# A change to a kernel

A Trainium2 kernel in Tile. Each change is traced through the code before it is run; then its result is given, and at the end why.

## The inputs

From the reference program:

~~~python
D_MODEL = 1024
BATCH = 1
SEQ = 1024
DEPTH = 1
DA_HEADS = 8
DA_HEAD_DIM = 64
DA_V_DIM = 2 * DA_HEAD_DIM
DA_QK_WIDTH = 2 * DA_HEADS * DA_HEAD_DIM
DA_WIDTH = DA_HEADS * DA_V_DIM
GLA_HEADS = 4
GLA_K_DIM = 128
GLA_V_DIM = 256
GLA_QK_WIDTH = GLA_HEADS * GLA_K_DIM
GLA_WIDTH = GLA_HEADS * GLA_V_DIM
GLA_GATE_RANK = 16
GLA_GATE_NORMALIZER = 16.0
GLA_CHUNK = 64
MIX_WIDTH = DA_WIDTH + GLA_WIDTH
Q_BLOCK = 128
NORM_EPS = 1e-6
IN_SPLITS = (DA_QK_WIDTH, DA_QK_WIDTH, DA_WIDTH, DA_WIDTH,
             GLA_QK_WIDTH, GLA_QK_WIDTH, GLA_WIDTH, GLA_WIDTH, GLA_GATE_RANK)
IN_WIDTH = sum(IN_SPLITS)
kernel_name = "hymba_diffattn_gla_sandwich"
_drawn_inputs = setup_inputs
def setup_inputs(seed: int = 0) -> dict:
    key = jax.random.key(seed)
    ks = jax.random.split(key, 14)
    f32 = jnp.float32
    L = DEPTH
    return {
        "x": jax.random.normal(ks[0], (BATCH, SEQ, D_MODEL), f32),
        "pre_norm_g": 1.0 + 0.02 * jax.random.normal(ks[1], (L, D_MODEL), f32),
        "post_norm_g": 1.0 + 0.02 * jax.random.normal(ks[2], (L, D_MODEL), f32),
        "w_in": jax.random.normal(ks[3], (L, D_MODEL, IN_WIDTH), f32) * D_MODEL ** -0.5,
        "w_gk_up": jax.random.normal(ks[4], (L, GLA_GATE_RANK, GLA_QK_WIDTH), f32) * GLA_GATE_RANK ** -0.5,
        "b_gk": 0.01 * jax.random.normal(ks[5], (L, GLA_QK_WIDTH), f32),
        "lambda_q1": 0.1 * jax.random.normal(ks[6], (L, DA_HEAD_DIM), f32),
        "lambda_k1": 0.1 * jax.random.normal(ks[7], (L, DA_HEAD_DIM), f32),
        "lambda_q2": 0.1 * jax.random.normal(ks[8], (L, DA_HEAD_DIM), f32),
        "lambda_k2": 0.1 * jax.random.normal(ks[9], (L, DA_HEAD_DIM), f32),
        "attn_subln_g": 1.0 + 0.02 * jax.random.normal(ks[10], (L, DA_V_DIM), f32),
        "gla_norm_g": 1.0 + 0.02 * jax.random.normal(ks[11], (L, GLA_V_DIM), f32),
        "w_out": jax.random.normal(ks[12], (L, MIX_WIDTH, D_MODEL), f32) * MIX_WIDTH ** -0.5,
    }
def setup_inputs(seed=0):
    import zlib
    import numpy as np
    out = dict(_drawn_inputs(seed))
    spreads = {}
    factors = {'post_norm_g': 3.944,
     'b_gk': 8.0,
     'lambda_q1': 4.685,
     'lambda_k2': 8.0,
     'attn_subln_g': 5.6,
     'gla_norm_g': 5.111}
    for name, (base, spread) in spreads.items():
        noise = np.random.default_rng([zlib.crc32(name.encode()), seed]).standard_normal(out[name].shape)
        drawn = base * np.exp(spread * noise) if base else spread * noise
        out[name] = __import__('jax').numpy.asarray(drawn.astype(out[name].dtype))
    for name, factor in factors.items():
        out[name] = (out[name] * factor).astype(out[name].dtype)
    return out
~~~

## The kernel

This version passes the check below. Parts that the changes do not touch are left out, as marked.

~~~python
from contextlib import ExitStack
import concourse.bass as bass
import concourse.tile as tile
from concourse import mybir
from concourse.masks import make_identity
from concourse._compat import with_exitstack
F32 = mybir.dt.float32
F32R = mybir.dt.float32r
AF = mybir.ActivationFunctionType
ALU = mybir.AluOpType
PSUM = bass.MemoryType.PSUM
P = 128
S = 1024
D = 1024
NT = S // P
KT = D // P
HB = 4
DA_HEADS = 8
GLA_HEADS = 4
EPS = 1e-6
BIG = 1e30
LAM_INIT = 0.2
QA, KA, VA, GA, QB, KB, VB, GB, GKL = 0, 1024, 2048, 3072, 4096, 4608, 5120, 6144, 7168
GK_RANK = 16
QSCALE = 128.0 ** -0.5
# ... lines 26 to 43 left out
):
    nc = tc.nc
    act, dve, pool, pe, sp = nc.scalar, nc.vector, nc.gpsimd, nc.tensor, nc.sync
    def fp(t):
        return t.bitcast(F32)
    def cols(half):
        return slice(half * 512, half * 512 + 512)
    const = ctx.enter_context(tc.tile_pool(name="const", bufs=1))
    pre_g = const.tile([P, KT], F32, name="pre_g")
    ident = const.tile([P, P], F32, name="ident")
    make_identity(nc, ident)
    eps_t = const.tile([P, 1], F32, name="eps_t")
    pool.memset(eps_t, EPS)
    ones = const.tile([P, P], F32R, name="ones")
    pool.memset(fp(ones), 1.0)
    NZ = 512
    maskt = const.tile([P, NZ + P], F32, name="maskt")
# ... lines 61 to 65 left out
    dsteps = [const.tile([P, NT], F32, name=f"dstep{g}") for g in range(GLA_HEADS)]
    bgk = const.tile([P, GLA_HEADS], F32, name="bgk")
    sub_g = const.tile([P, 1], F32, name="sub_g")
    gla_g = const.tile([P, 2], F32, name="gla_g")
    lam = const.tile([P, 1], F32, name="lam")
    lams = const.tile([P, 2], F32, name="lams")
# ... lines 72 to 79 left out
    gg_d = [tc.dram_tile([2, P, S], F32, name=f"gg{g}_d") for g in range(GLA_HEADS)]
    mixd = tc.dram_tile([2 * D, S], F32, name="mixd")
    yd = [[tc.dram_tile([P, 512], F32, name=f"y{st}{dh}_d") for dh in range(2)] for st in range(NT)]
    psum = ctx.enter_context(tc.tile_pool(name="psum", bufs=1, space=PSUM))
    def bank(i, shape, name):
        return psum.tile(shape, F32, tag=f"b{i}", name=name)
    free = list(range(8))
    def take_bank(shape, name):
        i = free.pop(0)
        return bank(i, shape, name), i
    def mm(*a, **k):
        tc.keep_in_program_order(pe.matmul(*a, **k))
    def tr(dst, src):
        tc.keep_in_program_order(pe.transpose(dst, src, ident))
    hw = ctx.enter_context(tc.tile_pool(name="hw", bufs=1, side="right", reuse_waits="tile"))
    hpool_cm = tc.tile_pool(name="hpool", bufs=1, side="right")
    hpool = hpool_cm.__enter__()
    H = {}
    def block(n):
        if n not in H:
            H[n] = [
                (hw if n in ("h11", "h12") else hpool).tile(
                    [P, HB, 512], F32R, tag=f"{n}_{part}", name=f"{n}_{part}"
                )
                for part in ("hi", "lo")
            ]
        return H[n]
    for n in ("h11", "h12"):
        block(n)
    kp = ctx.enter_context(tc.tile_pool(name="kp", bufs=1))
    ap_cm = tc.tile_pool(name="ap", bufs=1)
    ap = ap_cm.__enter__()
    def t2k(tag, bufs, name, dt=F32, shape=(P, 512)):
        return ap.tile(list(shape), dt, tag=tag, name=name, bufs=bufs)
    def t_c(name):
        return t2k("c", 4, name)
    def t_st(name, dt=F32):
        return t2k("st", 4, name, dt)
    pairs = [("VB", g, VB + 256 * g) for g in range(4)]
    pairs += [("QB", 0, QB), ("KB", 0, KB), ("GB", 0, GB), ("GB", 1, GB + 256)]
    pairs += [("QB", 2, QB + 256), ("KB", 2, KB + 256), ("GB", 2, GB + 512), ("GB", 3, GB + 768)]
    for h in range(0, DA_HEADS, 2):
        if h == DA_HEADS - 2:
            pairs += [("GA", g, GA + g * P) for g in range(0, DA_HEADS, 2)]
        pairs += [("VA", h, VA + h * P), ("KA", h, KA + h * P), ("QA", h, QA + h * P)]
    raws = {}
    def load_raw(p):
        if p < len(pairs) and p not in raws:
            c0 = pairs[p][2]
            raws[p] = []
            for kh in range(2):
                r = ap.tile([P, HB, 256], F32, tag="raw", name="w_raw", bufs=4)
                rows = slice(kh * 512, kh * 512 + 512)
                sp.dma_start(r, w_in[0, rows, c0 : c0 + 256].rearrange("(k p) c -> p k c", p=P))
                raws[p].append(r)
    EARLY = 4
    order = [(0, 1), (1, 1), (0, 2), (1, 2), (2, 1), (3, 1), (2, 2), (3, 2), (0, 4), (1, 4)]
    n_early = len(order)
    y, z = len(pairs) - 2, len(pairs) - 1
    for p in range(y):
        for n in (1, 2, 5, 6, 4, 7):
# ... lines 141 to 147 left out
    LEAD = 8
    ts, ws, early = {}, {}, {}
    def load_early(p):
        c0 = pairs[p][2]
        r = kp.tile([P, 2, HB, P], F32, tag=f"ks{p % 2}", name="w_early")
        for kh in range(2):
            rows = slice(kh * 512, kh * 512 + 512)
            sp.dma_start(r[:, kh], w_in[0, rows, c0 : c0 + P].rearrange("(k p) c -> p k c", p=P))
        early[p] = r
    def prepare(i):
# ... lines 158 to 162 left out
        else:
# ... lines 164 to 169 left out
            def t(tag, n_bufs, a, b):
                r = ap.tile([P, HB, P], F32, tag=tag, name=tag, bufs=n_bufs)
                dve.tensor_tensor(r, a, b, ALU.subtract)
                return r
            if n == 5:
                src = ts[p] = t("t1", 2, b12, b11)
            elif n == 6:
                src = ts[p]
                dve.tensor_tensor(src, b22, src, ALU.subtract)
            elif n == 4 and i < n_early:
                src = t("t3", 1, b12, b11)
                dve.tensor_tensor(src, b22, src, ALU.subtract)
                dve.tensor_tensor(src, b21, src, ALU.subtract)
            elif n == 4:
                src = ts.pop(p)
                dve.tensor_tensor(src, b21, src, ALU.subtract)
            elif n == 7:
                src = t("t3", 1, b22, b12)
            else:
                src = {1: b11, 2: b21, 3: b22}[n]
        w = ap.tile([P, 2, HB, P], F32R, tag="ring", name="w", bufs=NRING)
        act.copy(w[:, 0], src)
        dve.tensor_tensor(w[:, 1], src, fp(w[:, 0]), ALU.subtract)
        ws[i] = w
    LEFT = {1: "h11", 2: "h12", 3: "s4", 4: "h22", 5: "s1", 6: "s2", 7: "s3"}
    NRING = 5
    def multiply(i, ps, start):
        hi, lo = H[LEFT[order[i][1]]]
        w = ws.pop(i)
        for j, (a, b) in enumerate(((0, hi), (1, hi), (0, lo))):
            for k in range(HB):
                mm(
                    ps, w[:, a, k, :], b[:, k, :],
                    start=(start and j == 0 and k == 0), stop=(j == 2 and k == HB - 1),
                    skip_group_check=not start,
                )
    later = []
    def after(steps, fn):
        later.append([steps, fn])
    def tick():
        for item in list(later):
            item[0] -= 1
            if item[0] <= 0:
                later.remove(item)
                item[1]()
    def turned(c, sink):
        def go():
            pt, i = take_bank([P, 4, P], "vtr")
            for j in range(4):
                tr(pt[:, j, :], c[:, j * P : (j + 1) * P])
            sink(pt)
            free.append(i)
        after(3 if made[0] < 16 else 2, go)
    decs = {}
    def take(kind, n, half, unit, c):
        cs = cols(half)
        if kind in ("QA", "KA"):
            h = n + unit
            st = ap.tile([P, 2, 512], F32R, tag="st", name="qk_st", bufs=2)
            scale = -0.125 if kind == "QA" else 1.0
            act.activation(st[:, 0], c, AF.Copy, scale=scale)
            dve.scalar_tensor_tensor(st[:, 1], c, scale, fp(st[:, 0]), ALU.mult, ALU.subtract)
            d = qk_d["q" if kind == "QA" else "k"][h]
            for m in range(2):
                rows = slice(64 * m, 64 * m + 64)
                sp.dma_start(d[m, :, :, cs].rearrange("t p s -> p t s"), fp(st[rows]))
        elif kind == "VA":
            def sink(pt):
                st = ap.tile([P, 2, 4, P], F32R, tag="st", name="v_st", bufs=2)
                act.copy(st[:, 0], pt)
                dve.tensor_tensor(st[:, 1], pt, fp(st[:, 0]), ALU.subtract)
                for t in range(2):
                    sp.dma_start(v_d[n + unit][t, :, half * 4 : half * 4 + 4, :], fp(st[:, t]))
            turned(c, sink)
        elif kind == "VB":
            def sink(pt):
                st = ap.tile([P, 4, P], F32, tag="st", name="gv_st", bufs=2)
                act.copy(st, pt)
                sp.dma_start(gv_d[n][unit, :, half * 4 : half * 4 + 4, :], st)
            turned(c, sink)
        elif kind in ("GA", "GB"):
            g = ap.tile([P, 512], F32, tag="st", name="g_st", bufs=2)
# ... lines 252 to 257 left out
        elif kind == "QB":
            g = n + unit
            e_q, _ = decs[g]
            q = ap.tile([P, 2, 512], F32, tag="st", name="gq_st", bufs=2)
# ... lines 262 to 269 left out
        else:
            g = n + unit
            k = ap.tile([P, 512], F32, tag="st", name="gk_st", bufs=2)
# ... lines 273 to 275 left out
    def step(i):
        p, n = order[i]
        kind, m, _ = pairs[p]
        def snap(k, ps):
            b[k] = t_c("s") if k == "s3" and p >= len(pairs) - 2 else t2k("s", 2, "s")
            act.copy(b[k], ps)
# ... lines 282 to 285 left out
        ps = b[name]
        multiply(i, ps, n not in (6, 7, 3))
        def done(half, unit, p0, p1):
            c = t_c("c")
            dve.tensor_tensor(c, p0, p1, ALU.add)
            take(kind, m, half, unit, c)
        if n == 1:
# ... lines 293 to 296 left out
        elif n == 6:
            snap("s2", ps)
        elif n == 7:
            snap("s3", ps)
# ... lines 301 to 304 left out
        elif n == 3:
            done(0, 1, ps, b["s2"])
            free.append(b["iz"])
        tick()
    dec_n = [0]
    def t_dec(name):
        dec_n[0] += 1
        return kp.tile([P, S], F32, tag=("k0", "k1", "q0", "q1")[dec_n[0] % 4], name=name)
    xs, x2 = [], []
    def load_x(st):
        if st < 4:
            if st % 2 == 0:
                tag = ("s3_hi", "s3_lo")[st // 2]
                x2.append(hpool.tile([P, 2, D], F32, tag=tag, name="x2"))
            xt = x2[-1][:, st % 2, :]
        else:
            xt = t_dec("xt")
        sp.dma_start(xt, x[0, st * P : (st + 1) * P, :])
        xs.append(xt)
    def norm_x(*sts):
        n = len(sts)
        ssq = const.tile([P, 4, 4], F32, tag="ssq", name="ssq", bufs=2)
        for i, st in enumerate(sts):
            junk = hpool.tile([P, D], F32, tag=("s2_hi", "s2_lo")[st % 2], name="junk")
            act.activation(junk, xs[st], AF.Square, scale=D**-0.5, accum_out=ssq[:, 0, i : i + 1])
        rstd(nc, ssq[:, :, :n], eps_t)
        for i, st in enumerate(sts):
            pool.tensor_scalar(xs[st], xs[st], ssq[:, 1, i : i + 1], 1.0, ALU.mult, ALU.mult)
    for st in range(4):
        load_x(st)
    sp.dma_start(pre_g, pre_norm_g[0].rearrange("(k p) -> p k", p=P))
    load_raw(0)
    load_x(4)
# ... lines 338 to 343 left out
    wl = const.tile([P, KT, GK_RANK], F32, name="wl")
    sp.dma_start(wl, w_in[0, :, GKL : GKL + GK_RANK].rearrange("(k p) c -> p k c", p=P))
    norm_x(0)
    norm_x(1)
    norm_x(2)
    norm_x(3)
    def put(ps, k, dst, j):
        hi, lo = dst
        act.activation(hi[:, j], ps, AF.Copy, scale=pre_g[:, k : k + 1])
        dve.scalar_tensor_tensor(
            lo[:, j], ps, pre_g[:, k : k + 1], fp(hi[:, j]), ALU.mult, ALU.subtract
        )
    f1 = [hpool.tile([P, HB, 512], F32, tag=f"s4_{n}", name=f"f1{n}") for n in ("hi", "lo")]
    def first(h):
        ps = [take_bank([P, 512], "xT") for _ in range(HB)]
        for i in range(4):
            for j in range(HB):
                k = h * HB + j
                tr(ps[j][0][:, i * P : (i + 1) * P], xs[i][:, k * P : (k + 1) * P])
        hi, lo = H[("h11", "h12")[h]]
        for j in range(HB):
            put(ps[j][0], h * HB + j, (hi, lo), j)
            free.append(ps[j][1])
            pool.tensor_tensor(f1[h][:, j], fp(hi[:, j]), fp(lo[:, j]), ALU.add)
    def parts(n, j, f):
        hi, lo = block(n)
        act.copy(hi[:, j], f)
        dve.tensor_tensor(lo[:, j], f, fp(hi[:, j]), ALU.subtract)
    def blocks(j):
        pss = []
        for k in (j, j + HB):
            ps, i = take_bank([P, 512], "xT")
            for n in range(4):
                tr(ps[:, n * P : (n + 1) * P], xs[4 + n][:, k * P : (k + 1) * P])
            pss.append(ps)
            free.append(i)
        k = j + HB
        h21 = t_c("h21")
        act.activation(h21, pss[0], AF.Copy, scale=pre_g[:, j : j + 1])
        put(pss[1], k, block("h22"), j)
        s1 = t_c("s1")
        dve.scalar_tensor_tensor(s1, pss[1], pre_g[:, k : k + 1], h21, ALU.mult, ALU.add)
        parts("s1", j, s1)
        h11 = f1[0][:, j]
        dve.tensor_tensor(h21, h11, h21, ALU.subtract)
        dve.tensor_tensor(h11, s1, h11, ALU.subtract)
        parts("s2", j, h11)
        parts("s3", j, h21)
    made = [0]
    fill = []
    def go(n):
        for _ in range(n):
            i = made[0]
            if i == len(order):
                return
            made[0] = i + 1
            for a in range(4):
                prepare(i + a)
            step(i)
            if fill and next(fill[0], 0) == 0:
                fill.pop(0)
# ... lines 405 to 415 left out
    s4 = [kp.tile([P, 2, 512], F32, tag=f"k{i}", name="s4") for i in range(2)]
# ... lines 417 to 420 left out
    gkl = kp.tile([P, S], F32R, tag="ks0", name="gkl")
    ku = kp.tile([P, 2, 512], F32R, tag="ks1", name="ku")
    up, keep = ku[:, 0], fp(ku)[:, 1]
    def low_rank():
        R = GK_RANK
        pool.memset(keep, 1.0)
        pool.memset(keep.rearrange("p (c i) -> p c i", i=64)[:, :, 0:1], 0.0)
        gk_up = t_c("gk_up")[:R]
        sp.dma_start(gk_up, w_gk_up[0])
        wl2 = kp.tile([P, KT + HB, 64], F32R, tag="q0", name="wl2")
        wd = const.tile([P, HB, R], F32, name="wd")
        pool.memset(fp(wl2), 0.0)
        dve.tensor_tensor(wd, wl[:, HB:], wl[:, :HB], ALU.subtract)
        for dst, src in ((wl2[:, :KT], wl), (wl2[:, KT:], wd)):
            dve.tensor_copy(dst[:, :, :R], src)
            dve.tensor_tensor(dst[:, :, 32 : 32 + R], src, fp(dst[:, :, :R]), ALU.subtract)
        pool.memset(fp(gkl), 0.0)
        pool.memset(fp(up), 0.0)
        dve.tensor_copy(up[0:R], gk_up)
        dve.tensor_copy(up[32 : 32 + R], gk_up)
        dve.tensor_tensor(up[64 : 64 + R], gk_up, fp(up[0:R]), ALU.subtract)
        dve.tensor_tensor(up[96 : 96 + R], gk_up, fp(up[0:R]), ALU.subtract)
        go(2)
        for half in range(2):
            cs = cols(half)
            ps, i = take_bank([P, 512], "gkl_ps")
            terms = ((0, "h11"), (HB, "h12")) if half == 0 else ((0, "s1"), (KT, "h22"))
            for part in range(2):
                for o, n in terms:
                    for k in range(HB):
                        mm(
                            ps[:64], wl2[:, o + k, :], H[n][part][:, k, :],
                            start=(part == 0 and o == 0 and k == 0),
                            stop=(part == 1 and o != 0 and k == HB - 1),
                        )
            free.append(i)
            low = t_c("low")[:R]
            act.copy(low, ps[32 : 32 + R])
            dve.tensor_tensor(low, low, ps[:R], ALU.add)
            dve.tensor_copy(gkl[0:R, cs], low)
            dve.tensor_copy(gkl[64 : 64 + R, cs], low)
            dve.tensor_tensor(gkl[32 : 32 + R, cs], low, fp(gkl[0:R, cs]), ALU.subtract)
            dve.tensor_tensor(gkl[96 : 96 + R, cs], low, fp(gkl[0:R, cs]), ALU.subtract)
            go(1)
    def decay(g):
        b, t = t_dec("b"), t_dec("t")
        for half in range(2):
            cs = cols(half)
            ps, i = take_bank([P, 512], "gk")
            mm(ps, up[:, g * P : (g + 1) * P], gkl[:, cs], start=True, stop=True)
            act.activation(t[:, cs], ps, AF.Abs, bias=bgk[:, g : g + 1])
            dve.tensor_scalar(b[:, cs], ps, bgk[:, g : g + 1], 0.0, ALU.add, ALU.min)
            free.append(i)
        act.activation(t, t, AF.Exp, scale=-1.0)
        act.activation(t, t, AF.Ln, bias=1.0)
        dve.tensor_tensor(t, b, t, ALU.subtract)
        for half in range(2):
            cs = cols(half)
            dve.tensor_tensor_scan(b[:, cs], keep, t[:, cs], 0.0, ALU.mult, ALU.add)
        b4 = b.rearrange("p (n c i) -> p n c i", c=2, i=64)
        dstep = dsteps[g]
        last = const.tile([P, NT, 2], F32, tag="last", name="last", bufs=2)
# ... lines 483 to 489 left out
        act.activation(dstep, dstep, AF.Exp, scale=1.0 / 16)
        act.activation(t, b, AF.Exp, scale=-1.0 / 16)
        act.activation(b, b, AF.Exp, scale=1.0 / 16)
# ... lines 493 to 517 left out
    def mean_square(os, tile):
        sq = tile("sq")
        act.activation(sq, os[0], AF.Square)
        for o in os[1:]:
            sq2 = tile("sq")
            act.activation(sq2, o, AF.Square)
            dve.tensor_tensor(sq, sq, sq2, ALU.add)
        return sq
    def gla(g):
        u = None
        for half in range(2):
            cs = cols(half)
            kq = kp.tile([P, 2, 512], F32, tag="q0", name="kq")
            v = kp.tile([P, 2, 4, P], F32, tag="k0", name="gv")
            qd = kp.tile([P, 512], F32, tag="q1", name="gqd")
            gates = kp.tile([P, 2, 512], F32, tag="ks1", name="gg")
# ... lines 534 to 540 left out
            o = kp.tile([P, 2, 512], F32, tag="ks0", name="go")
            an = kp.tile([P, 2, 4, P], F32, tag="k1", name="gan")
# ... lines 543 to 561 left out
            for m in range(2):
# ... lines 563 to 571 left out
                for i in range(min(2, NT - 1 - n)):
                    u1, u = u, ap.tile([P, 256], F32, tag="gu", name="gu", bufs=4)
# ... lines 574 to 597 left out
            hl = kp.tile([P, 2, 512], F32R, tag="k1", name="sq_hl")
# ... lines 599 to 610 left out
            for t in range(2):
# ... lines 612 to 615 left out
                e = D + g * 256 + t * P
                sp.dma_start(mixd[e : e + P, cs], o[:, t])
            yield
    def chain(*streams):
        for st in streams:
            yield from st
    def load_qk(h, n, half):
        if h % 2 and half == 0 and n != "q":
            t = smps[0].tile([P, 2, 512], F32R, tag=f"{n}0", name=f"{n}0")
        else:
            t = kp.tile([P, 2, 512], F32R, tag=f"{n}{half}", name=f"{n}{half}")
        for m in range(2):
            d = qk_d["q" if n == "q" else "k"][h][m, :, :, cols(half)]
            if n != "ks":
                sp.dma_start(fp(t[:, m]), d.rearrange("t p s -> (t p) s"))
            else:
                for i in range(2):
                    sp.dma_start(fp(t[64 * i : 64 * i + 64, m]), d[1 - i])
        qk[h, n, half] = t
    qk, smps = {}, []
    go(order.index((10, 5)) - made[0])
    fill.append(chain(*(gla(g) for g in range(GLA_HEADS))))
    go(len(order) - made[0] - LEAD)
    for _ in fill[0] if fill else ():
        pass
    fill.clear()
    for n in ("q", "k", "ks"):
        load_qk(0, n, 1)
        if n != "q":
            load_qk(0, n, 0)
    load_qk(0, "q", 0)
    E, wo, wo_pair = D // P, {}, {}
    wo_raw = [hpool.tile([P, 2, D], F32, tag=f"s1_{n}", name="wo_raw") for n in ("hi", "lo")]
    for i in range(4):
        e = E + i
        sp.dma_start(wo_raw[i // 2][:, i % 2], w_out[0, e * P : (e + 1) * P, :])
    def first_weights(e):
        i = e % 8 // 2
        if e % 2 == 0:
            wo_pair[i] = [
                hw.tile([P, 2, D], F32R, tag=f"{('h11', 'h12')[i]}_{n}", name=f"wo_{n}")
                for n in ("hi", "lo")
            ]
        return [t[:, e % 2] for t in wo_pair[i]]
    def split(dst, src):
        hi, lo = dst
        return act.copy(hi, src), dve.tensor_tensor(lo, src, fp(hi), ALU.subtract)
    go(LEAD - 5)
    for i in range(4):
        wo[E + i] = first_weights(E + i)
        split(wo[E + i], wo_raw[i // 2][:, i % 2])
        go(1)
    go(1)
    for _ in range(4):
        tick()
    ap_cm.__exit__(None, None, None)
    hpool_cm.__exit__(None, None, None)
    order_b = list(free)
    assert len(order_b) == 8
    SC, TR, PO, Y = order_b[:3], order_b[3:5], order_b[5], order_b[6:]
    def merge(*streams):
        now = [st[0] for st in streams]
        live = [iter(st[3]) for st in streams]
        until = [None] * len(streams)
        while any(live):
            ready = [i for i, it in enumerate(live) if it and (until[i] is None or until[i]())]
            i = min(ready, key=lambda i: now[i])
            now[i] = max(now[i], min(now[k] for k in ready))
            c = next(live[i], None)
            until[i] = None
            if c is None:
                live[i] = None
            elif callable(c):
                until[i] = c
            else:
                begin, end, cost, _ = streams[i]
                now[i] += c * (end - begin) / cost
    smp_cm = tc.tile_pool(name="sm", bufs=1, reuse_waits="tile")
    smp = smp_cm.__enter__()
    smps.append(smp)
    pp = ctx.enter_context(tc.tile_pool(name="pp", bufs=1, side="right", reuse_waits="tile"))
    stored, last_mix = [], {}
    def parts_of(n):
        return [(0, max(n, 256))] if n <= 512 else [(0, 512), (512, max(n, 768))]
    def load_v(h):
        v = [smp.tile([P, NT, P], F32R, tag=f"v{t}", name=f"v{t}", bufs=2) for t in range(2)]
        for t in range(2):
            sp.dma_start(fp(v[t]), v_d[h][t])
        return v
    n_sc, n_tr = [0], [0]
    def sc_bank(name, shape):
        n_sc[0] += 1
        return bank(SC[n_sc[0] % 3], shape, name)
    def tr_bank(name, shape):
        n_tr[0] += 1
        return bank(TR[n_tr[0] % 2], shape, name)
    w, used = {}, set()
    def scores(h, qb):
        n = (qb + 1) * P
        qc = slice(qb % 4 * P, qb % 4 * P + P)
        st = smp.tile([P, 6], F32, tag="stt", name="stt", bufs=4)
        p0 = pp.tile([P, n], F32, tag=f"p0_{qb}", name="p0", bufs=1)
        p1 = smp.tile([P, S], F32, tag="p1", name="p1", bufs=2)
        for m, p in enumerate((p0, p1)):
            q = qk[h, "q", qb // 4][:, m, qc]
            parts = parts_of(n)
            for i, (a, b) in enumerate(parts):
                sc = sc_bank("sc", [P, 512])
                for j, name in enumerate(("k", "ks")):
                    for half in range(2):
                        lo, hi = max(a, half * 512), min(b, half * 512 + 512)
                        if lo < hi:
                            mm(
                                sc[:, lo - a : hi - a], q,
                                qk[h, name, half][:, m, lo - half * 512 : hi - half * 512],
                                start=(j == 0), stop=(j == 1),
                            )
                e = min(b, n)
                last = i == len(parts) - 1
                dve.tensor_tensor_reduce(
                    p[:, a:e], sc[:, : e - a],
                    maskt[:, NZ + P - (e - a) :] if last else maskt[:, : e - a],
                    1.0, 3e38 if i == 0 else st[:, 4 + m : 5 + m], ALU.add, ALU.min,
                    st[:, m : m + 1] if last else st[:, 4 + m : 5 + m],
                )
                c = 0.08 + (e - a) / 512 * 0.56
                if last:
                    act.activation(
                        p[:, :n], p[:, :n], AF.Exp, bias=st[:, m : m + 1], scale=-1.0,
                        accum_out=st[:, 2 + m : 3 + m],
                    )
                if last and m:
                    dve.reciprocal(st[:, 4:6], st[:, 2:4])
                    pool.tensor_scalar(
                        p1[:, :n], p1[:, :n], st[:, 5:6], lam, ALU.mult, ALU.mult
                    )
                    dve.scalar_tensor_tensor(
                        p0[:, :n], p0[:, :n], st[:, 4:5], p1[:, :n], ALU.mult, ALU.subtract
                    )
                    w[h, qb] = p0
                    c += 0.25 + n / 1024 * 1.4
                yield c
    def all_scores():
        for h in range(DA_HEADS):
            for qb in range(NT - 1, -1, -1):
                if qb % 2 and h:
                    yield lambda h=h, qb=qb: (h - 1, qb // 2) in used
                yield from scores(h, qb)
                if qb == 4 and h + 1 < DA_HEADS:
                    for n in ("q", "k", "ks"):
                        load_qk(h + 1, n, 1)
                    for n in ("k", "ks"):
                        load_qk(h + 1, n, 0)
            if h + 1 < DA_HEADS:
                load_qk(h + 1, "q", 0)
    def values(h, j, v, o):
        yield lambda: (h, 2 * j) in w
        po = bank(PO, [P, 256], "po")
        def turn(g):
            n = 512 if g < j else 384
            pt = tr_bank("wtr", [P, 512])
            for c in range(0, n, P):
                t, i = (c // 256, c % 256 // P) if c < 256 or g < j else (1, 1)
                kt = 2 * g + t
                tr(pt[:, c : c + P], w[h, 2 * j + i][:, kt * P : (kt + 1) * P])
            hi = smp.tile([P, 512], F32R, tag="wt_hi", name="wt_hi", bufs=3)
            lo = smp.tile([P, 512], F32R, tag="wt_lo", name="wt_lo", bufs=3)
            act.copy(hi[:, :n], pt[:, :n])
            dve.tensor_tensor(lo[:, :n], pt[:, :n], fp(hi[:, :n]), ALU.subtract)
            return hi, lo
        def times(g, wt):
            hi, lo = wt
            for t in range(2):
                kt = 2 * g + t
                end = kt == 2 * j + 1
                ns = 256 if not end else P
                for i, (a, b) in enumerate(((v[0], hi), (v[1], hi), (v[0], lo))):
                    mm(
                        po[:, 256 - ns :], a[:, kt, :], b[:, 256 * t : 256 * t + ns],
                        start=(kt == 0 and i == 0), stop=(kt >= 2 * j and i == 2),
                        skip_group_check=end,
                    )
        ready = []
        for g in range(j + 1):
            ready.append((g, turn(g)))
            if g == j:
                used.add((h, j))
            yield 0.5
            if len(ready) > 1:
                times(*ready.pop(0))
                yield 0.5
        if j == 0:
            yield 0.5
        times(*ready.pop(0))
        act.copy(o[:, j % 2 * 256 : j % 2 * 256 + 256], po)
        yield 0.5
    def attn_norm(h, half, o):
        if h < DA_HEADS - 1:
            gate = smp.tile([P, 512], F32, tag="gate", name="gate", bufs=2)
        else:
            gate = kp.tile([P, 512], F32, tag=("q1", "k1")[half], name="gate")
        sp.dma_start(gate, g_d[h][:, cols(half)])
        sq = smp.tile([P, 512], F32, tag="r", name="sq", bufs=1)
        act.activation(sq, o, AF.Square)
        hl = smp.tile([P, 2, 512], F32R, tag="sq_hl", name="sq_hl", bufs=1)
# ... lines 821 to 828 left out
        r = smp.tile([P, 512], F32, tag="r", name="r", bufs=1)
        act.activation(r, ms, AF.Ln, bias=eps_t, scale=1.0 / P)
        act.activation(r, r, AF.Exp, scale=-0.5)
# ... lines 832 to 839 left out
    def mingle(a, b):
        a, b = iter(a), iter(b)
        for c in a:
            yield c
            if callable(c):
                continue
            c = next(b, None)
            if c is not None:
                yield c
        yield from b
    def all_values():
        carry = iter(())
        nxt = load_v(0)
        for h in range(DA_HEADS):
            v = nxt
            o = [smp.tile([P, 512], F32, tag="o", name="o", bufs=3) for _ in range(2)]
            yield from mingle(values(h, 3, v, o[1]), carry)
            if h + 1 < DA_HEADS:
                nxt = load_v(h + 1)
            yield from values(h, 2, v, o[1])
            yield from mingle(
                chain(values(h, 1, v, o[0]), values(h, 0, v, o[0])), attn_norm(h, 1, o[1])
            )
            carry = attn_norm(h, 0, o[0])
        yield next(carry)
        yield lambda: (ENDS[2], 0) in ps_d
        early_ends()
        yield from carry
    wop = ctx.enter_context(tc.tile_pool(name="wop", bufs=1, side="right", reuse_waits="tile"))
    md = mixd.rearrange("(e p) s -> p e s", p=P)
    def pin(first, ins):
        if first:
            tc.keep_in_program_order(ins)
    def load_weights(e):
        raw = wop.tile([P, D], F32, tag="m_raw", name="wo_raw", bufs=3)
        sp.dma_start(raw, w_out[0, e * P : (e + 1) * P, :])
        return raw
    def out_weights(e, raw=None):
        raw = load_weights(e) if raw is None else raw
        if e % 8 < 4:
            wo[e] = first_weights(e)
        else:
            wo[e] = [wop.tile([P, D], F32R, tag=f"wo_{n}{e % 8}", name="wo") for n in ("hi", "lo")]
        for ins in split(wo[e], raw):
            pin(e >= E, ins)
    def load_mix(st, e, n, pool_d=None):
        rows = slice(st * P, (st + 1) * P)
        if pool_d:
            raw = pool_d.tile([P, 4, P], F32, tag="m_raw", name="m_raw", bufs=4)
        else:
            raw = wop.tile([P, 8, P], F32, tag="m_raw", name="m_raw", bufs=3)
        sp.dma_start(raw[:, :n, :], md[:, e : e + n, rows])
        return raw
    def mix_part(st, e, n, raw=None, pool_d=None):
        raw = load_mix(st, e, n, pool_d) if raw is None else raw
        if pool_d:
            hi, lo = (
                pool_d.tile([P, 4, P], F32R, tag=f"m_{p}", name=f"m_{p}", bufs=4) for p in ("hi", "lo")
            )
        else:
            hi = wop.tile([P, 8, P], F32R, tag="m_hi", name="m_hi", bufs=2)
            lo = wop.tile([P, 8, P], F32R, tag="m_lo", name="m_lo", bufs=2)
        pin(pool_d or n == 8 and st == 0, act.copy(hi[:, :n, :], raw[:, :n, :]))
        pin(
            n == 8 and st == 0,
            dve.tensor_tensor(lo[:, :n, :], raw[:, :n, :], fp(hi[:, :n, :]), ALU.subtract),
        )
        return hi, lo
    def last_part(st, part):
        src = last_mix[st // 4][:, st % 4 * P : st % 4 * P + P]
        hi, lo = part
        pin(True, act.copy(hi[:, 3, :], src))
        dve.tensor_tensor(lo[:, 3, :], src, fp(hi[:, 3, :]), ALU.subtract)
    def times(ps, part, e0, dh, e, last):
        mh, ml = part
        hi, lo = wo[e]
        for i, (a, b) in enumerate(((mh, hi), (ml, hi), (mh, lo))):
            mm(
                ps, a[:, e - e0, :], b[:, cols(dh)],
                start=(e == e0 and i == 0), stop=(e == last and i == 2),
            )
    def y_bank(st, dh, name):
        return bank(Y[dh], [P, 512], name)
    def y_tile(ps):
        y = smp.tile([P, 512], F32, tag="yst", name="yst", bufs=2)
        act.copy(y, ps)
        return y
    def out_early():
        raws = [load_mix(0, E, 8), load_weights(E + 4), load_weights(E + 5)]
        yield 4.0
        part = mix_part(0, E, 8, raws.pop(0))
        raws.append(load_weights(E + 6))
        yield 1.4
        ps = [y_bank(0, dh, "ypart") for dh in range(2)]
        for e in range(E, E + 8):
            if E + 2 <= e < E + 6:
                out_weights(e + 2, raws.pop(0))
            if e == E + 2:
                raws.append(load_weights(E + 7))
            elif e == E + 6:
                nxt = mix_part(1, E, 8)
            yield 1.0
            for dh in range(2):
                times(ps[dh], part, E, dh, e, E + 7)
            yield 1.0
        for dh in range(2):
            sp.dma_start(yd[0][dh], y_tile(ps[dh]))
        for st in range(1, NT):
            part, nxt = nxt, mix_part(st + 1, E, 8) if st + 1 < NT else None
            if st <= NT - LAST:
                rows = slice(ENDS[st - 1] * P, ENDS[st - 1] * P + P)
                sp.dma_start(out[0, rows, :], x[0, rows, :])
            if st < NT - 1:
                for dh in range(2):
                    ps = y_bank(st, dh, "ypart")
                    for e in range(E, E + 8):
                        times(ps, part, E, dh, e, E + 7)
                        yield 0.69
                    sp.dma_start(yd[st][dh], y_tile(ps))
        ps = [y_bank(NT - 1, dh, "ypart") for dh in range(2)]
        raws = [load_weights(0), load_weights(1)]
        for e in range(E, E + 8):
            for dh in range(2):
                times(ps[dh], part, E, dh, e, E + 7)
                yield 0.69
            if E < e < E + 5:
                out_weights(e - E - 1, raws.pop(0))
            if E < e < E + 3:
                raws.append(load_weights(e - E + 1))
        for dh in range(2):
            sp.dma_start(yd[NT - 1][dh], y_tile(ps[dh]))
        yield lambda: len(stored) >= 8
        nxt = mix_part(0, 0, 4)
        yield 0.7
        for st in range(NT):
            part, nxt = nxt, mix_part(st + 1, 0, 4) if st + 1 < NT else None
            if st < 4:
                out_weights(4 + st)
            for dh in range(2):
                ps = y_bank(st, dh, "ypart")
                for e in range(4):
                    times(ps, part, 0, dh, e, 3)
                    yield 0.69
                pool.dma_start(yd[st][dh], y_tile(ps), accum_op=ALU.add)
        yield lambda: len(stored) >= 2 * (DA_HEADS - 1) - 1
        mix_pair(0)
        for n, st in enumerate(ENDS[:2]):
            for dh in range(2):
                yp = smp.tile([P, 512], F32, tag="yst", name="yp", bufs=2)
                sp.dma_start(yp, yd[st][dh])
                seed(st, dh, (Y, SC)[n][dh], yp)
            yield 0.7
        for st in ENDS[:2]:
            for dh in range(2):
# ... lines 994 to 996 left out
            if st == ENDS[0]:
                mix_pair(2)
                yp = smp.tile([P, 512], F32, tag="yst", name="yp", bufs=2)
                sp.dma_start(yp, yd[ENDS[2]][0])
                seed(ENDS[2], 0, SC[2], yp)
    def mix_pair(n):
        raw, hi, lo = (
            wop.tile([P, 2, 4, P], F32 if t == "m_raw" else F32R, tag=t, name=t, bufs=b)
            for t, b in (("m_raw", 3), ("m_hi", 2), ("m_lo", 2))
        )
        for i, st in enumerate(ENDS[n : n + 2]):
            sp.dma_start(raw[:, i, :3], md[:, 4:7, st * P : st * P + P])
            parts_d[st] = hi[:, i], lo[:, i]
        act.copy(hi[:, :, :3], raw[:, :, :3])
        dve.tensor_tensor(lo[:, :, :3], raw[:, :, :3], fp(hi[:, :, :3]), ALU.subtract)
    def early_ends():
        for e in range(4, 7):
            last_times(ENDS[2], 0, parts_d[ENDS[2]], e)
        for st in ENDS[:2]:
            last_part(st, parts_d[st])
            for dh in range(2):
                last_times(st, dh, parts_d[st], 7)
        open_bank(PO)
    parts_d, ps_d = {}, {}
    opened = dict.fromkeys(Y)
    LAST, ENDS = 2, [4, 5, 6, 7, 0, 1, 2, 3]
    def open_bank(b):
        if b not in opened:
            opened[b] = bank(b, [P, 512], "yps")
            mm(opened[b], ones, wo[4][0][:, :512], start=True, stop=True)
    def seed(st, dh, b, yp):
        open_bank(b)
        ps = ps_d[st, dh] = opened.pop(b, None) or bank(b, [P, 512], "yps")
        opened[b] = None
        pin(b not in Y, act.copy(ps, yp))
    def last_times(st, dh, part, e):
        mh, ml = part
        hi, lo = wo[e]
        for i, (a, b) in enumerate(((mh, hi), (ml, hi), (mh, lo))):
            mm(
                ps_d[st, dh], a[:, e - 4, :], b[:, cols(dh)],
                start=False, stop=(e == 7 and i == 2), skip_group_check=True,
            )
    T = 8 * 36.0
    LAG = 21.0
    s_cost = sum(
        2 * sum(0.08 + (min(b, n) - a) / 512 * 0.56 for a, b in parts_of(n)) + 0.25 + n / 1024 * 1.4
        for n in range(P, S + 1, P)
    )
    merge(
        [0.0, T, DA_HEADS * s_cost, all_scores()],
        [LAG, T + LAG, DA_HEADS * 10.5, all_values()],
        [4.0, T + LAG, 5.4 + 16.0 + 14 * 5.52 + 0.7 + 16 * 2.76 + 11.8, out_early()],
    )
    smp_cm.__exit__(None, None, None)
    fin = ctx.enter_context(tc.tile_pool(name="fin", bufs=3, reuse_waits="tile"))
    post_g = fin.tile([P, D], F32, name="post_g", bufs=1)
    sp.dma_start(post_g, post_norm_g[0:1, :].to_broadcast([P, D]))
    banks = [Y[0], Y[1], SC[0], SC[1], SC[2], PO, TR[0], TR[1]]
    raws_d, yps, xts = {}, {}, {}
    def fetch(n):
        if n >= NT:
            return
        st = ENDS[n]
        if n > 3:
            raws_d[n] = load_mix(st, 4, 3, fin)
        if n > 1:
            yps[n] = [fin.tile([P, 512], F32, name="yp", bufs=6) for _ in range(2)]
            for dh in range(int(n == 2), 2):
                sp.dma_start(yps[n][dh], yd[st][dh])
        if n >= NT - LAST:
            xts[n] = fin.tile([P, D], F32, name="xt", bufs=2)
            sp.dma_start(xts[n], x[0, st * P : st * P + P, :])
    def prime(n):
        if n < 2 or n >= NT:
            return
        st = ENDS[n]
        if n > 3:
            parts_d[st] = mix_part(st, 4, 3, raws_d[n], fin)
        last_part(st, parts_d[st])
        for dh in range(int(n == 2), 2):
            seed(st, dh, banks[(2 * n + dh) % 8], yps[n][dh])
    def finish(n):
        st = ENDS[n]
        rows = slice(st * P, (st + 1) * P)
        y = fin.tile([P, D], F32, name="y")
        ssq = fin.tile([P, 4, 1], F32, name="ssq")
        for dh in range(2):
            for e in range((8, 8, 7 - 3 * dh)[n] if n < 3 else 4, 8):
                last_times(st, dh, parts_d[st], e)
            junk = fin.tile([P, 512], F32, name="junk", bufs=2)
# ... lines 1088 to 1113 left out
def rstd(nc, t, eps_t):
    nc.scalar.activation(t[:, 1], t[:, 0], AF.Ln, bias=eps_t)
    nc.scalar.activation(t[:, 1], t[:, 1], AF.Exp, scale=-0.5)
    nc.vector.tensor_tensor(t[:, 2], t[:, 1], t[:, 1], ALU.mult)
    nc.vector.scalar_tensor_tensor(t[:, 2], t[:, 0], EPS, t[:, 2], ALU.add, ALU.mult)
    nc.vector.tensor_scalar(t[:, 2], t[:, 2], -0.5, 1.5, ALU.mult, ALU.add)
    nc.vector.tensor_tensor(t[:, 1], t[:, 1], t[:, 2], ALU.mult)
_INS = [
# ... lines 1122 to 1124 left out
_TC = {"schedule_with_timeline_sim": True}
_OUTS = [((1, 1024, 1024), "float32")]
def kernel(**inputs):
# ... lines 1128 to 1134 left out
    for name in _INS:
        a = _np.ascontiguousarray(inputs[name])
        arrays[f"in_{name}_dram"] = a
        args.append(nc.dram_tensor(f"in_{name}_dram", a.shape, _mybir.dt.from_np(a.dtype), kind="ExternalInput").ap())
    for i, (shape, dtype) in enumerate(_OUTS):
        dt = _mybir.dt.from_np(_np.dtype(dtype))
        args.append(nc.dram_tensor(f"out_{i}_dram", shape, dt, kind="ExternalOutput").ap())
# ... lines 1142 to 1147 left out
~~~

## The check

Each version is built for the chip and then run in the instruction-level simulator with its race detector on. The run must end, and the outputs must be finite and agree with the reference within bounds. A version can fail by a data race, a semaphore race, a deadlock, NaN or inf, wrong values, a read of memory that it has not written, or a refusal by the build. The simulator fills memory that was never written with NaN and refuses most reads of bytes that still belong to an earlier tile. Tile gives a tile its slot at its first write; tiles of one tag take their slots in the order in which the code first writes them, while other ready work may be reordered; a deadlock over slots is found when the kernel is built.

## Change 1, to the kernel above

~~~diff
--- before.py
+++ after.py
@@ -97,13 +97,20 @@
     H = {}
     def block(n):
         if n not in H:
+            pool_h, pieces = (hw, 2) if n in ("h11", "h12", "s2") else (hpool, 1)
             H[n] = [
-                (hw if n in ("h11", "h12") else hpool).tile(
-                    [P, HB, 512], F32R, tag=f"{n}_{part}", name=f"{n}_{part}"
-                )
+                [
+                    pool_h.tile(
+                        [P, HB // pieces, 512], F32R, tag=f"{n}_{part}{i}", name=f"{n}_{part}"
+                    )
+                    for i in range(pieces)
+                ]
                 for part in ("hi", "lo")
             ]
         return H[n]
+    def at(part, j):
+        per = HB // len(part)
+        return part[j // per][:, j % per]
     for n in ("h11", "h12"):
         block(n)
     kp = ctx.enter_context(tc.tile_pool(name="kp", bufs=1))
@@ -199,7 +206,7 @@
         for j, (a, b) in enumerate(((0, hi), (1, hi), (0, lo))):
             for k in range(HB):
                 mm(
-                    ps, w[:, a, k, :], b[:, k, :],
+                    ps, w[:, a, k, :], at(b, k),
                     start=(start and j == 0 and k == 0), stop=(j == 2 and k == HB - 1),
                     skip_group_check=not start,
                 )
@@ -314,7 +321,7 @@
     def load_x(st):
         if st < 4:
             if st % 2 == 0:
-                tag = ("s3_hi", "s3_lo")[st // 2]
+                tag = ("s3_hi0", "s3_lo0")[st // 2]
                 x2.append(hpool.tile([P, 2, D], F32, tag=tag, name="x2"))
             xt = x2[-1][:, st % 2, :]
         else:
@@ -325,7 +332,7 @@
         n = len(sts)
         ssq = const.tile([P, 4, 4], F32, tag="ssq", name="ssq", bufs=2)
         for i, st in enumerate(sts):
-            junk = hpool.tile([P, D], F32, tag=("s2_hi", "s2_lo")[st % 2], name="junk")
+            junk = hw.tile([P, D], F32, tag=("s2_hi0", "s2_lo0")[st % 2], name="junk")
             act.activation(junk, xs[st], AF.Square, scale=D**-0.5, accum_out=ssq[:, 0, i : i + 1])
         rstd(nc, ssq[:, :, :n], eps_t)
         for i, st in enumerate(sts):
@@ -349,11 +356,11 @@
     norm_x(3)
     def put(ps, k, dst, j):
         hi, lo = dst
-        act.activation(hi[:, j], ps, AF.Copy, scale=pre_g[:, k : k + 1])
+        act.activation(at(hi, j), ps, AF.Copy, scale=pre_g[:, k : k + 1])
         dve.scalar_tensor_tensor(
-            lo[:, j], ps, pre_g[:, k : k + 1], fp(hi[:, j]), ALU.mult, ALU.subtract
+            at(lo, j), ps, pre_g[:, k : k + 1], fp(at(hi, j)), ALU.mult, ALU.subtract
         )
-    f1 = [hpool.tile([P, HB, 512], F32, tag=f"s4_{n}", name=f"f1{n}") for n in ("hi", "lo")]
+    f1 = [hpool.tile([P, HB, 512], F32, tag=f"s4_{n}0", name=f"f1{n}") for n in ("hi", "lo")]
     def first(h):
         ps = [take_bank([P, 512], "xT") for _ in range(HB)]
         for i in range(4):
@@ -364,11 +371,11 @@
         for j in range(HB):
             put(ps[j][0], h * HB + j, (hi, lo), j)
             free.append(ps[j][1])
-            pool.tensor_tensor(f1[h][:, j], fp(hi[:, j]), fp(lo[:, j]), ALU.add)
+            pool.tensor_tensor(f1[h][:, j], fp(at(hi, j)), fp(at(lo, j)), ALU.add)
     def parts(n, j, f):
         hi, lo = block(n)
-        act.copy(hi[:, j], f)
-        dve.tensor_tensor(lo[:, j], f, fp(hi[:, j]), ALU.subtract)
+        act.copy(at(hi, j), f)
+        dve.tensor_tensor(at(lo, j), f, fp(at(hi, j)), ALU.subtract)
     def blocks(j):
         pss = []
         for k in (j, j + HB):
@@ -449,7 +456,7 @@
                 for o, n in terms:
                     for k in range(HB):
                         mm(
-                            ps[:64], wl2[:, o + k, :], H[n][part][:, k, :],
+                            ps[:64], wl2[:, o + k, :], at(H[n][part], k),
                             start=(part == 0 and o == 0 and k == 0),
                             stop=(part == 1 and o != 0 and k == HB - 1),
                         )
@@ -644,26 +651,38 @@
         if n != "q":
             load_qk(0, n, 0)
     load_qk(0, "q", 0)
-    E, wo, wo_pair = D // P, {}, {}
-    wo_raw = [hpool.tile([P, 2, D], F32, tag=f"s1_{n}", name="wo_raw") for n in ("hi", "lo")]
+    E, wo = D // P, {}
+    md = mixd.rearrange("(e p) s -> p e s", p=P)
+    wo_raw = [hpool.tile([P, 2, D], F32, tag=f"s1_{n}0", name="wo_raw") for n in ("hi", "lo")]
     for i in range(4):
         e = E + i
         sp.dma_start(wo_raw[i // 2][:, i % 2], w_out[0, e * P : (e + 1) * P, :])
     def first_weights(e):
-        i = e % 8 // 2
-        if e % 2 == 0:
-            wo_pair[i] = [
-                hw.tile([P, 2, D], F32R, tag=f"{('h11', 'h12')[i]}_{n}", name=f"wo_{n}")
-                for n in ("hi", "lo")
-            ]
-        return [t[:, e % 2] for t in wo_pair[i]]
+        i = e % 8
+        return [
+            hw.tile([P, D], F32R, tag=f"{('h11', 'h12')[i // 2]}_{n}{i % 2}", name=f"wo_{n}")
+            for n in ("hi", "lo")
+        ]
+    n_mix = [0]
+    def mix_tiles():
+        n_mix[0] += 1
+        return [
+            hw.tile([P, 8, P], F32R, tag=f"s2_{n}{n_mix[0] % 2}", name=f"m_{n}")
+            for n in ("hi", "lo")
+        ]
     def split(dst, src):
         hi, lo = dst
         return act.copy(hi, src), dve.tensor_tensor(lo, src, fp(hi), ALU.subtract)
-    go(LEAD - 5)
+    go(2)
+    m_raw = hw.tile([P, 8, P], F32, tag="s2_hi0", name="m_raw")
+    sp.dma_start(m_raw, md[:, E : E + 8, :P])
+    go(1)
     for i in range(4):
         wo[E + i] = first_weights(E + i)
         split(wo[E + i], wo_raw[i // 2][:, i % 2])
+        if i == 2:
+            mix0 = mix_tiles()
+            split(mix0, m_raw)
         go(1)
     go(1)
     for _ in range(4):
@@ -866,7 +885,6 @@
         early_ends()
         yield from carry
     wop = ctx.enter_context(tc.tile_pool(name="wop", bufs=1, side="right", reuse_waits="tile"))
-    md = mixd.rearrange("(e p) s -> p e s", p=P)
     def pin(first, ins):
         if first:
             tc.keep_in_program_order(ins)
@@ -897,8 +915,7 @@
                 pool_d.tile([P, 4, P], F32R, tag=f"m_{p}", name=f"m_{p}", bufs=4) for p in ("hi", "lo")
             )
         else:
-            hi = wop.tile([P, 8, P], F32R, tag="m_hi", name="m_hi", bufs=2)
-            lo = wop.tile([P, 8, P], F32R, tag="m_lo", name="m_lo", bufs=2)
+            hi, lo = mix_tiles()
         pin(pool_d or n == 8 and st == 0, act.copy(hi[:, :n, :], raw[:, :n, :]))
         pin(
             n == 8 and st == 0,
@@ -925,11 +942,8 @@
         act.copy(y, ps)
         return y
     def out_early():
-        raws = [load_mix(0, E, 8), load_weights(E + 4), load_weights(E + 5)]
-        yield 4.0
-        part = mix_part(0, E, 8, raws.pop(0))
-        raws.append(load_weights(E + 6))
-        yield 1.4
+        raws = [load_weights(E + i) for i in (4, 5, 6)]
+        part = mix0
         ps = [y_bank(0, dh, "ypart") for dh in range(2)]
         for e in range(E, E + 8):
             if E + 2 <= e < E + 6:
@@ -1001,8 +1015,8 @@
                 seed(ENDS[2], 0, SC[2], yp)
     def mix_pair(n):
         raw, hi, lo = (
-            wop.tile([P, 2, 4, P], F32 if t == "m_raw" else F32R, tag=t, name=t, bufs=b)
-            for t, b in (("m_raw", 3), ("m_hi", 2), ("m_lo", 2))
+            t.rearrange("p (a b) c -> p a b c", b=4)
+            for t in (wop.tile([P, 8, P], F32, tag="m_raw", name="m_raw", bufs=3), *mix_tiles())
         )
         for i, st in enumerate(ENDS[n : n + 2]):
             sp.dma_start(raw[:, i, :3], md[:, 4:7, st * P : st * P + P])
@@ -1046,7 +1060,7 @@
     merge(
         [0.0, T, DA_HEADS * s_cost, all_scores()],
         [LAG, T + LAG, DA_HEADS * 10.5, all_values()],
-        [4.0, T + LAG, 5.4 + 16.0 + 14 * 5.52 + 0.7 + 16 * 2.76 + 11.8, out_early()],
+        [2.0, T + LAG, 16.0 + 14 * 5.52 + 0.7 + 16 * 2.76 + 11.8, out_early()],
     )
     smp_cm.__exit__(None, None, None)
     fin = ctx.enter_context(tc.tile_pool(name="fin", bufs=3, reuse_waits="tile"))
~~~

### Trace

1. The hunks, in order.
 - `block` puts "s2" in `hw` beside h11/h12. Those three become two 4 KiB pieces per part, with tags such as "s2_hi0"; the other blocks stay whole under "…0" tags. `at(part, j)` picks a piece.
 - `multiply`, `put`, `first`, `parts` and `low_rank` index through `at`.
 - `load_x`, `junk`, `f1` and `wo_raw` follow the new tag names; `junk` moves to `hw`.
 - `first_weights` makes one [P, D] tile per e and part. `mix_tiles` alternates s2 tags 1 and 0.
 - `m_raw` (tag s2_hi0) is loaded after `go(2)`, and `mix0` is split at i == 2.
 - `md` moves up; `mix_part` and `mix_pair` use `mix_tiles`; `out_early` drops its first load and split; a merge start and cost change.

2. Indexing. With pieces = 2, `per = HB // len(part)` is 2, so j = 0, 1, 2, 3 gives piece 0 row 0, 0/1, 1/0, 1/1. With one piece per = 4 and the index is j of piece 0. Each result is [P, 512], the shape `b[:, k, :]` had. Printed users of `H` are `multiply`, `first`, `parts`, `put` and `low_rank`, and all are converted. Lines 405 to 415 and 417 to 420, which must fill "s4", are left out.

3. Shared tag sizes. `x2` is [P, 2, D] fp32, 8 KiB, in s3_hi0 and s3_lo0, which are [P, 4, 512], 8 KiB. `f1` in s4_hi0 and `wo_raw` in s1_hi0 match likewise. `junk` is [P, 1024], 4 KiB, matching the [P, 2, 512] piece s2_hi0. A new weight tile [P, 1024] F32R is 4 KiB in h11_hi0, also equal.

4. Space. In the first phase `hw` gains four 4 KiB slots and `hpool` loses two of 8 KiB: net zero. In the second phase `hw` keeps the 16 KiB, while `wop` no longer has m_hi and m_lo at two buffers of 4 KiB each, also 16 KiB. Net zero again, so no refusal comes from space.

5. Does `junk` still hold the s2 slot when s2 is written? `junk` is written by ACT in `norm_x` and never read. The first write of s2 comes in `parts("s2", j, h11)`, after the norms whose tiles feed the transposes. Its slot comes free once those ACT writes finish, and nothing later needs `junk`. Closed.

6. Step counts at the tail: formerly `go(LEAD - 5)` = 3, four `go(1)`, one `go(1)`, 8 in all. Now 2 + 1 + 4 + 1 = 8. All products are still made.

7. Is s2 still needed when `m_raw` takes s2_hi0? Only `LEFT[6]` reads s2. Six products remain after `go(2)`, and lines 141 to 147, which order the last two pairs, are left out. Printed facts bound them: s1 (n = 5) gets its new tile before the last 8 products, and h11 (n = 1) before the last 5. Of the last two pairs' 14 products, 8 precede `m_raw`; the two n = 5, two n = 1 and two n = 6 fit among them. Were one n = 6 to come later, the slot release would wait for that matmul and the DMA would be delayed. The printed lines give no failure.

8. Who writes the DRAM bytes `m_raw` reads? `md[:, E : E + 8, :P]` is rows 1024 to 2047, columns 0 to 127. `gla` writes `mixd[e : e + P, cs]` with e = 1024 + 256g + 128t for g = 0..3, t = 0..1, hence all eight row blocks. `for _ in fill[0] if fill else (): pass` exhausts gla before this load. The Trainium skill's DMA page says a reading DMA needs the writer's completion semaphore; Tile tracks `mixd` and emits that wait, as for the old load. Closed.

9. Mix slots by count. `mix0` is n_mix = 1: s2_hi1 and s2_lo1. `m_raw` sits in s2_hi0, so source and destination differ. `mix_part(1, E, 8)` at e = E + 6 is n_mix = 2: s2_hi0 and s2_lo0; its hi waits for both split reads of `m_raw`, already written in the code. `mix_part(2)` is 3, tag 1, after all `times` of row tile 0. Row tile 7 is 8, tag 0. `mix_part(0, 0, 4)` is 9, tag 1; its last is 16, tag 0. `mix_pair(0)` is 17, tag 1; `mix_pair(2)` is 18, tag 0. At most two are live, one per parity. The last pairs are read in `early_ends` and the finish, no later `mix_tiles` call overwrites them, and `hw` stays open.

10. `m_raw` buffers of `wop` in `out_early`: weights E+4, E+5, E+6 fill three. At e = E+2 the first is popped and split, then E+7 is loaded into its slot. Pops at E+2..E+5 number four, and three plus one were loaded. At e = E+6 the mix load takes the slot of E+5, split at E+3. No cyclic wait arises.

11. Weight slots. `first_weights(E + i)` uses tags h11_*0, h11_*1, h12_*0, h12_*1, at the times the pairs were formerly made or later. At row tile 7, `out_weights(e - E - 1)` for e = E+1 writes `wo[0]` over the slot of `wo[E]`, after both dh matmuls of e = E were written. Weight 1 follows at E+2, and so on to 3. Each old tile's readers precede it.

12. Does the lost pin on the first mix split matter? It was `pin(n == 8 and st == 0, ...)`. Now `split(mix0, m_raw)` is unpinned, but Tile still makes the first matmul wait for it, and its inputs depend only on earlier gla and s2 work. No cycle through PE's fixed order.

13. `mix_pair` shapes. [P, 8, P] rearranged with b = 4 gives [P, 2, 4, P]. `raw[:, i, :3]` is [P, 3, P], matching `md[:, 4:7, ...]`. Row 3 is filled by `last_part` before e = 7 is multiplied. The copy and subtraction are SBUF to SBUF on ACT and DVE, with fp32-sized elements. Legal.

14. The merge numbers alter only interleaving. The `stored` conditions and data gates remain, and shared tags such as "yst" are still consumed in written order.

15. Weighing: no certain fault appears. The riskiest new access is `m_raw` in s2_hi0 near the end of the projection; the slot release after the n = 6 matmuls and the drained gla stores close it. A slot deadlock from the unseen tail order is the residual risk. The forecast is a pass.

Verdict before the run: it passes the check (chance of passing: 80 in 100).

### Result

The version deadlocked.

~~~text
DeadlockException: Deadlock detected!
Tile sc_9494 (needed by I-9495, InstMatmult from kernel.py::91) is waiting for a slot of tag 'b4' of pool 'psum' (bufs=1); all of that tag's slots are held by yps_9468.
If the tiles on a line above must be live at the same time, raise bufs= for their tag or give some of them another tag.
  line 1156, in kernel: with _tile.TileContext(nc, **_TC) as tc:
~~~

## Trying a fix

The last score matmul needs a tile of tag b4, held by `yps_9468`. Scores write 8 × 24 = 192 `sc` tiles, so the last takes `SC[0]`, which `out_early` seeds through `(Y, SC)[n][dh]`. That seed stays live until head 7's product, which needs this score. Step 14 is wrong: `merge` decides who writes first. With 11.8 cost left, then `yield 0.7`, the SC seeds moved from about 287.2 to 286.3; the last two score pieces are written near 286.5 and 286.9. The edited `merge` line set this off, assuming that left-out yields lift no clock, as is likely. `stored` does not gate scores. A repair must put every score before these seeds; a gate on `w` does so under any costs, and covers `SC[2]` too.

~~~diff
--- before.py
+++ after.py
@@ -1004,4 +1004,5 @@
                 seed(st, dh, (Y, SC)[n][dh], yp)
             yield 0.7
+            yield lambda: (DA_HEADS - 1, 0) in w
         for st in ENDS[:2]:
             for dh in range(2):
~~~

`w[7, 0]` is set after the last score tile is written, so both SC seeds, and later `SC[2]`, follow all scores. The gate is no cycle: scores wait only for head 6's `used`, and `all_values` waits for `ps_d` after its last values. Slots and space are unchanged. The remaining risk is a fault in the new s2 slots or the earlier tail that the deadlock hid; the counts show none, so a pass is likely. Chance of passing: 85 in 100.

The patched version passed the check.

The run confirms that the gate after `yield 0.7` removes the deadlock; the patched version was not run on a chip. It does not test the clock values, which assume that left-out lines lift no clock. No message says that `b4` is `SC[0]` or that `sc_9494` is the last score tile; both come from the counts and the clocks, since left-out lines help to set the order of `free`. "which needs this score" is wrong: row tile 5 reads blocks 4 to 7, and its e = 7 matmuls are only written later. "must put every score before these seeds" is too strict for `SC[1]`: its seed need only follow score tile 190, the last on that bank. The patch cures the fault and gives up seeding a bank of `SC` before the last scores; the seeds in `Y` are not gated.

## Why change 1 failed

A PSUM tag here has one slot, so a long-lived `yps` may take a bank of `SC` only after the last `sc` on that bank is written. The `e = 7` matmuls that `early_ends` writes for row tile 5 come after every score, because `values` waits on `(h, 2 * j) in w`, and `mm` keeps that order on TensorE. Before the change only the pacing in `merge` kept this order.

On a chip. The build stops while the instructions are being ordered, so no program exists and nothing reaches a chip.

The trace in hindsight. Step 14 went wrong: "The merge numbers alter only interleaving. The `stored` conditions and data gates remain". It assumed that some gate covered every shared slot. `len(stored) >= 2 * (DA_HEADS - 1) - 1` asks for 13 and does not test whether the last head's scores have been written; no printed condition in `out_early` did. The step named "yst" and never the PSUM tags.

The printed `(Y, SC)[n][dh]` beside `bank(SC[n_sc[0] % 3], shape, name)`, with the old and new `merge` triples, would have shown the order turning over, with an old margin of about 0.35 time units by nominal clocks. Step 15 put the remaining deadlock risk in the projection's tail order, the wrong place. Steps 9 and 10 counted the SBUF slots soundly, but the fault lies in PSUM.

To carry over. When a change edits the start, cost or yields of a stream that a virtual-time merge interleaves, recompute the order of first writes for every tag the streams share, in PSUM or SBUF. Where a long-lived tile is released only after work that is ordered behind a short-lived tile on the same slot, check that it is first written after the last such tile. An explicit condition keeps this under any costs, pacing only under the costs counted.
